# A change to a kernel

A Trainium2 kernel in raw Bass. Each change is traced through the code before it is run; then its result is given, and at the end why.

## The inputs

From the reference program:

~~~python
D_MODEL = 1024
BATCH = 1
SEQ = 512
DEPTH = 1
D_MIX = D_MODEL
D_REC = D_MIX // 2
D_ATT = D_MIX - D_REC
N_LRU_BLOCKS = 8
LRU_BLOCK = D_REC // N_LRU_BLOCKS
LRU_C = 8.0
CONV_WIDTH = 4
HEAD_DIM = 64
N_HEADS = D_ATT // HEAD_DIM
DILATED_PATTERNS = ((128, 1), (512, 4), (2048, 16))
ROPE_THETA = 10000.0
NORM_EPS = 1e-6
NEG_INF = -1e30
D_IN_PROJ = 2 * D_REC + 4 * D_ATT
SPLIT_IDX = (D_REC, 2 * D_REC, 2 * D_REC + D_ATT, 2 * D_REC + 2 * D_ATT, 2 * D_REC + 3 * D_ATT)
DEPTH_2 = 2
GRID_W = 64
CTX_LEN = 256
Q_BLOCK = 128
EPS = 1e-6
N_MOD = 6
A_HEADS = D_MODEL // 256
A_VDIM = 2 * HEAD_DIM
B_HEADS = D_MODEL // 128
B_KV_HEADS = B_HEADS // 4
B_GROUP = B_HEADS // B_KV_HEADS
A_Q = A_HEADS * 2 * HEAD_DIM
A_K = A_HEADS * 2 * HEAD_DIM
A_V = A_HEADS * A_VDIM
B_Q = B_HEADS * HEAD_DIM
B_K = B_KV_HEADS * HEAD_DIM
B_V = B_KV_HEADS * HEAD_DIM
EVEN_SPLITS = [A_Q, A_Q + A_K, A_Q + A_K + A_V, A_Q + A_K + A_V + B_Q, A_Q + A_K + A_V + B_Q + B_K]
MLA_NOPE = 64
def setup_inputs(seed=0):
    out = dict(first_inputs(seed))
    for name, value in second_inputs(seed + 1).items():
        if name != "x":
            out[name + "_2"] = value
    return out
def setup_inputs(seed=0):
    import zlib
    import numpy as np
    out = dict(_drawn_inputs(seed))
    spreads = {}
    factors = {'conv_b': 4.05,
     'b_rg_a': 8.0,
     'b_rg_x': 8.0,
     'b_ada_2': 4.578,
     'norm_mix_2': 3.808,
     'a_qk_norm_2': 6.244,
     'diff_lambda_2': 4.528,
     'a_subln_2': 2.972,
     'b_qk_norm_2': 8.0,
     'mla_q_norm_2': 8.0,
     'mla_kv_norm_2': 5.1,
     'mla_qk_norm_2': 8.0}
    for name, (base, spread) in spreads.items():
        noise = np.random.default_rng([zlib.crc32(name.encode()), seed]).standard_normal(out[name].shape)
        drawn = base * np.exp(spread * noise) if base else spread * noise
        out[name] = __import__('jax').numpy.asarray(drawn.astype(out[name].dtype))
    for name, factor in factors.items():
        out[name] = (out[name] * factor).astype(out[name].dtype)
    return out
~~~

## The kernel

This version passes the check below. Parts that the changes do not touch are left out, as marked.

~~~python
from contextlib import ExitStack
import numpy as np
import concourse.bass as bass
from concourse import mybir
ALU = mybir.AluOpType
ACT = mybir.ActivationFunctionType
F32 = mybir.dt.float32
FR = mybir.dt.float32r
I32 = mybir.dt.int32
U32 = mybir.dt.uint32
AX = mybir.AxisListType.X
D = 1024
# ... lines 13 to 35 left out
def constants():
    ident = np.eye(128, dtype=np.float32)
# ... lines 38 to 51 left out
        row, col = (t // 64).astype(np.float32), (t % 64).astype(np.float32)
# ... lines 53 to 55 left out
        both = np.stack([c_, s_], 1).astype(np.float32)
        return both.reshape(4, 128, 2 * dim).transpose(1, 0, 2).reshape(128, 8 * dim)
    return {"k_ident": ident, "k_mask": mask.astype(np.float32), "k_sel": sel.reshape(128, 384), "k_inv": inv,
# ... lines 59 to 62 left out
        self.sems, self.n, self.found, self.bank = {}, {}, {}, {}
# ... lines 64 to 67 left out
    def up(self, name, *key, by=1):
        n = self.n[name] = self.n.get(name, 0) + by
        self.found[(name, *key)] = n
        return self.sem(name), by
# ... lines 72 to 80 left out
    def up(self, name, *key, by=1):
        return self.c.up(name, *key, by=by)
    def read(self, *label):
        return self.c.sem(f"read{self.c.bank[label][0]}"), 1
    def bank_of(self, label):
        return self.c.bank[label][0]
    def wait_ge(self, name, *key):
        if name == "read":
            b, v = self.c.bank[key]
            name = f"read{b}"
        elif name == "full":
            name = f"full{self.c.bank[key][0]}"
            v = self.c.value(name, key)
        else:
            v = self.c.value(name, key)
        if self.seen.get(name, 0) < v:
            self.e.wait_ge(self.c.sem(name), v)
            self.seen[name] = v
# ... lines 99 to 101 left out
    def fill(self, b, *label):
        n = self.n.get(b, 0)
        if n and self.e.seen.get(f"read{b}", 0) < n:
            self.e.e.wait_ge(self.c.sem(f"read{b}"), n)
            self.e.seen[f"read{b}"] = n
        self.n[b] = n + 1
        self.c.bank[label] = (b, n + 1)
        return b
    def full(self, *label):
        return self.e.up(f"full{self.c.bank[label][0]}", *label)
def program(nc, T, out, known):
    ctx = ExitStack()
    with ctx:
        C = Counts(nc, ctx, known)
        v, s, g, pe, sp = nc.vector, nc.scalar, nc.gpsimd, nc.tensor, nc.sync
        V, S, G, P, Q = (Engine("V", v, C), Engine("S", s, C), Engine("G", g, C), Engine("P", pe, C),
                         Engine("Q", sp, C))
        K = Banks(P, C)
        arena = nc.sbuf_tensor("AR", [128, 207 * 256], F32)
        AR = arena.__enter__()
# ... lines 122 to 129 left out
        PS = ctx.enter_context(nc.psum_tensor("PS", [128, 8, 512], F32))
        psf = PS[:].rearrange("p b n -> p (b n)")
        def bank(b):
            return PS[:, b, :]
# ... lines 134 to 147 left out
        M = Region(52, 11)
        XN0, H0, F0 = 63 * 256, 87 * 256, 111 * 256
# ... lines 150 to 153 left out
        HT6 = AR[:, H0:H0 + 24 * 256].rearrange("p (c t) -> p c t", c=8)
        HT4 = AR[:, H0:H0 + 16 * 256].rearrange("p (c t) -> p c t", c=8)
# ... lines 156 to 166 left out
        ident, sel, mask, inv = M.take(128), M.take(384), M.take(512), M.take(32)
        gq, gm = M.take(256), M.take(192)
        rows, rowsc = AR[0:NROWS - 24, H0:H0 + 128], AR[0:24, H0 + 256:H0 + 384]
        WAX = AR[:, H0 + 4096:H0 + 5120].rearrange("p (a c n) -> p a c n", a=2, c=4)
        pos_i = AR[0:4, H0 + 5120:H0 + 5248].bitcast(I32)
        pos_f = AR[0:4, H0 + 5248:H0 + 5376]
        dlam = AR[:, H0 + 5376:H0 + 5632]
        COL = M.take(NROWS)
        brows = AR[0:48, H0 + 128:H0 + 256]
        prows = AR[0:6, F0 + 8192:F0 + 9216]
        sl = AR[:, H0 + 5632:H0 + 5888].rearrange("p (k m) -> p k m", m=32)
# ... lines 178 to 187 left out
        IDX = M.take(16, 96, U32)
        GT = M.take(16)
        MSC = M.take(104)
        GTC = M.take(16)
# ... lines 192 to 206 left out
        two, eight, ten = [0, 1], [0, 1, 2, 3, 6, 9, 4, 5], [4, 5, 0, 1, 3, 11, 9, 6, 2, 10]
# ... lines 208 to 241 left out
        for i, (a, b) in enumerate(EVEN_CH):
# ... lines 243 to 309 left out
        ADA_NO = {a: i for i, a in enumerate(ADA)}
# ... lines 311 to 321 left out
                e.wait_ge("full", "adab", l, j, ada_groups(l, j)[-1][0], 1)
            else:
                e.wait_ge("full", "adat", l, j, 1)
        def row_mem(l, j):
            return AR[:, H0:H0 + 1024] if j == 4 else RB1
# ... lines 327 to 351 left out
        def pe_ada_end(l, j, b, b2=None):
# ... lines 353 to 355 left out
            if j in (2, 5):
                for n, (gi, si, np_) in enumerate(ada_groups(l, j)):
                    for h in range(2):
                        b_ = K.fill(b2 if b2 and h else b, "adab", l, j, gi, h)
                        pe.matmul(bank(b_)[0:np_, :], sel[:, 128 * si:128 * si + np_], row_mem(l, j)[:, 512 * h:512 * h + 512],
                                  start=True, stop=True).then_inc(*K.full("adab", l, j, gi, h))
            else:
                for hf, b_ in enumerate((b, b2)):
                    K.fill(b_, "adat", l, j, hf)
                    for k in range(4 * hf, 4 * hf + 4):
                        m = pe.transpose(bank(b_)[:, 128 * (k % 4):128 * (k % 4) + 128],
                                         row_mem(l, j)[:, perm(k) if j > 2 else slice(128 * k, 128 * k + 128)], ident)
# ... lines 368 to 436 left out
        def act_norm(tag):
            src, xn, nt = NORM[tag][0:3]
            for j in range(nt):
                junk = xn[:, j, :]
                if tag in ("m0", "m1"):
                    junk = AR[:, H0 + 5120:H0 + 6144]
# ... lines 443 to 478 left out
        def pe_hT(tag, behind=None, chunks=(0, 8)):
            n = chunks[0] * len(HTP[tag])
            xn_wait(P, tag)
            for c in range(*chunks):
                for pi, (j0, nj, m_) in enumerate(HTP[tag]):
                    b = K.fill(((4, 5, 2, 3) if tag in ("m0", "m1") else (4, 5, 6, 7))[n % 4], "hT", tag, c, pi)
                    n += 1
                    for j in range(nj):
                        m = pe.transpose(bank(b)[:, 128 * j:128 * j + 128],
                                         XN6[:, j0 + j, perm(c) if tag in ("m0", "m1") else
                                             slice(128 * c, 128 * c + 128)], ident)
# ... lines 490 to 498 left out
        def dve_hT(tag):
# ... lines 500 to 502 left out
            for c in range(8):
                for pi, (j0, nj, m_) in enumerate(HTP[tag]):
# ... lines 505 to 510 left out
        def act_hT(tag):
# ... lines 512 to 514 left out
            for c in range(8):
                for pi, (j0, nj, m_) in enumerate(HTP[tag]):
# ... lines 517 to 524 left out
        class Attn:
            def __init__(self, tag, units, Pb, Pt, masked=False, fill=(), fills=None, Rb=None):
# ... lines 527 to 538 left out
                for i, u in enumerate(units):
# ... lines 540 to 547 left out
        def pool_attn(A):
            for i, u in enumerate(A.units):
# ... lines 550 to 555 left out
        def pe_scores(A, i):
# ... lines 557 to 566 left out
            if u.get("khl"):
                at = 0
                for n0, n1, *parts in u["khl"]:
                    for n_, kk_ in enumerate(parts):
# ... lines 571 to 578 left out
        def pe_turn_p(A, i, behind=None):
# ... lines 580 to 585 left out
            for k in range(A.units[i]["nk"] // 128):
                m = pe.transpose(PS[:, 4 + k // 4, 128 * (k % 4):128 * (k % 4) + 128],
                                 pc[:, 128 * k:128 * k + 128], ident)
            if behind is not None:
                k = A.units[i]["nk"] // 128
                m = pe.transpose(PS[:, 4 + k // 4, 128 * (k % 4):128 * (k % 4) + 128], behind, ident)
            m.then_inc(*K.full("tr", A.tag, i))
        def pe_attn(A, fill=None):
# ... lines 594 to 631 left out
        def act_attn(A, fill=None):
# ... lines 633 to 680 left out
        def dve_attn(A, fill=None):
# ... lines 682 to 723 left out
        def pool_pairs(A, fill=None):
            n = len(A.units)
            for step in range(n + 4):
                if step < n and A.units[step].get("row") is not None:
# ... lines 728 to 738 left out
                    g.tensor_tensor(other, u["q"], own.bitcast(F32), ALU.subtract).then_inc(*G.up("qp", A.tag, step))
# ... lines 740 to 753 left out
        def pe_pairs(A, fill=None):
# ... lines 755 to 785 left out
        def act_pairs(A, fill=None):
# ... lines 787 to 800 left out
        def dve_pairs(A, fill=None):
# ... lines 802 to 835 left out
        def pe_outproj(key, O, OT):
            nts = OUTP[key]
            for k, (c, j0, nj) in enumerate(ot_parts(key)):
                b = K.fill(4 + k % 2, "ot", key, k)
                for j in range(nj):
                    m = pe.transpose(bank(b)[:, 128 * j:128 * j + 128], O[:, j0 + j, 128 * c:128 * c + 128], ident)
# ... lines 842 to 857 left out
        def act_outproj(key, OT, scale_blk):
            for k, (c, j0, nj) in enumerate(ot_parts(key)):
# ... lines 860 to 867 left out
        def dve_outproj(key, OT, scale_blk, tmps, l):
            nts = OUTP[key]
            for k, (c, j0, nj) in enumerate(ot_parts(key)):
# ... lines 871 to 911 left out
        def sp_loads_c():
            sp.dma_start(ident, T["k_ident"]).then_inc(*Q.up("dc", "x", by=16))
# ... lines 914 to 921 left out
        def sp_loads_late():
            sp.dma_start(mask, T["k_mask"]).then_inc(*Q.up("d1", "x", by=16))
            Q.wait_ge("wax0", 0)
            for a, nm in enumerate(("w_rg_a", "w_rg_x")):
# ... lines 926 to 928 left out
            for i, (nm, r) in enumerate((("a_qk_norm_2", 0), ("a_qk_norm_2", 1), ("b_qk_norm_2", 0),
# ... lines 930 to 939 left out
        def sp_loads():
            for l in range(-1, 2):
                b_ = (T["b_ada"] if l < 0 else T["b_ada_2"][l:l + 1])
                sp.dma_start(brows[16 * l + 16:16 * l + 32, :], b_.rearrange("a (r q) -> (a r) q", q=128)[0:16, :])\
                    .then_inc(*Q.up("d2", "x", by=16))
                if l >= 0:
                    sp.dma_start(prows[2 * l:2 * l + 2, :],
                                 b_[:, 3072:5120].rearrange("a (r q) -> (a r) q", q=1024))\
# ... lines 948 to 951 left out
        def pe_colc():
            P.wait_ge("dc", "x")
            K.fill(7, "colc")
            pe.transpose(bank(7)[:, 0:24], rowsc, ident[0:24, 0:24]).then_inc(*K.full("colc"))
        def pe_cols():
            P.wait_ge("d0", "x")
            K.fill(7, "col")
            pe.transpose(bank(7)[:, 0:NROWS - 24], rows, ident[0:NROWS - 24, 0:NROWS - 24]).then_inc(*K.full("col"))
# ... lines 960 to 962 left out
        def pe_bcols():
            P.wait_ge("d2", "x")
            K.fill(5, "bcol")
            pe.transpose(bank(5)[:, 0:48], brows, ident[0:48, 0:48]).then_inc(*K.full("bcol"))
            K.fill(4, "pcol")
            for k in range(8):
                m = pe.transpose(bank(4)[:, 6 * k:6 * k + 6], prows[:, perm(k)], ident[0:6, 0:6])
# ... lines 970 to 1009 left out
        def pe_pos():
            P.wait_ge("pos", 0)
            K.fill(6, "pos")
            pe.transpose(bank(6)[:, 0:4], pos_f, ident[0:4, 0:4]).then_inc(*K.full("pos"))
        ROPE = ((cosb, 0.25, TWO_PI / 4), (sinb, 0.0, 0.0))
        def dve_rope_angles():
# ... lines 1016 to 1023 left out
            for i, (dst, off, add_) in enumerate(ROPE):
# ... lines 1025 to 1040 left out
        def act_sin():
            for i, (dst, off, add_) in enumerate(ROPE):
# ... lines 1043 to 1054 left out
        def dve_lam_b():
            V.wait_ge("lam_e", 0)
            v.tensor_tensor(lamc[:, 4:5], lamc[:, 3:4], lamc[:, 2:3], ALU.subtract).then_inc(*V.up("lam"))
# ... lines 1058 to 1123 left out
        def act_lru(c, stage):
            if stage == 0:
# ... lines 1126 to 1128 left out
                for a, (dst, nbias) in enumerate(((A2, nba), (A3, nbx))):
# ... lines 1130 to 1148 left out
        def dve_lru(c, stage):
            if stage == 0:
                for a, dst in enumerate((A2, A3)):
# ... lines 1152 to 1178 left out
        def dve_rope(n, j):
# ... lines 1180 to 1195 left out
            v.tensor_tensor(dv[:, :, 0, :], dv[:, :, 0, :], tv[:, :, 0, :], ALU.subtract).then_inc(*V.up("rope"))
            V.wait_ge("read", "win", n, j)
            v.tensor_tensor(dv[:, :, 1, :], dv[:, :, 1, :], tv[:, :, 1, :], ALU.add).then_inc(*V.up("rope", n, j))
        def pe_qk_turn(n, j):
            b = K.fill(6 + j % 2, "qk", n, j)
            P.wait_ge("rope", n, j)
            for c in range(4):
                m = pe.transpose(bank(b)[:, 128 * c:128 * c + 128], stg[j % 2][:, 128 * c:128 * c + 128], ident)
# ... lines 1204 to 1250 left out
        def dve_s16():
            v.tensor_tensor(S16, ident[:, 0:16], ident[:, 32:48], ALU.add).then_inc(*V.up("s16"))
            for k in (64, 96):
                V.wait_ge("s16")
                v.tensor_tensor(S16, S16, ident[:, k:k + 16], ALU.add).then_inc(*V.up("s16", k))
# ... lines 1256 to 1288 left out
        AT1 = Attn("a1", units, [AR[:, H0 + 512 * i:H0 + 512 * i + 512] for i in range(4)],
                   [AR[:, H0 + 2048 + 512 * i:H0 + 2560 + 512 * i] for i in range(2)], masked=True, fill=fills)
# ... lines 1291 to 1368 left out
        def pe_ybT():
            P.wait_ge("yb", "n", 3)
            for c in range(4):
                b = K.fill(4 + c % 2, "ybT", c)
                for j in range(4):
                    m = pe.transpose(bank(b)[:, 128 * j:128 * j + 128], OO[:, j, 128 * c:128 * c + 128], ident)
# ... lines 1375 to 1487 left out
        for k, (i, j) in enumerate(HNS):
            nh = HEADS[i][0]
            rstd_mem(("h", i, j), nh, STG[k % 2][3][:, 8:8 + 3 * nh])
        def pe_even():
            nb_ = 0
            for kind, *ij in EVEN:
# ... lines 1494 to 1507 left out
                elif kind == "ht":
# ... lines 1509 to 1512 left out
                    for k in range(4 if i < 4 else 2):
                        m = pe.transpose(bank(b)[:, 128 * k:128 * k + 128], U_[:, 128 * k:128 * k + 128], ident)
# ... lines 1515 to 1592 left out
        Pb4 = [AR[:, H0 + 768 * i:H0 + 768 * i + 768] for i in range(4)]
        PTb = [AR[:, H0 + 3072 + 768 * i:H0 + 3840 + 768 * i] for i in range(2)]
        RbA = [AR[:, H0 + 4096 + 128 * i:H0 + 4224 + 128 * i] for i in range(2)]
        OT = AR[:, F0:F0 + 6144].rearrange("p (c t) -> p c t", c=8)
        units = []
        for j in range(6):
            k0, nk = (0, 768) if j < 4 else (512, 256)
            for h in range(4):
                for c in range(2):
                    units.append(dict(q=QK[64 * c:64 * c + 64, h, 128 * j:128 * j + 128], k=QK[:, 4 + h, k0:k0 + nk],
                                      row=c, nk=nk, dv=128, ready=QK_ready, vready=VV_ready,
                                      v=lambda k, h=h, k0=k0: VV[:, k0 // 128 + k, 128 * h:128 * h + 128],
                                      out=O6[:, j, 128 * h:128 * h + 128], skip=(c == 0), mix=(c == 1)))
        KHL = [[[(0, RK[3 * kv + p][:, 0:512]), (512, RK[3 * kv + 2][:, 256 * p:256 * p + 256])]
                for p in range(2)] for kv in range(2)]
        def khl(kv, p, r):
            return [(n0, n1, a[64 * r:64 * r + 64, :], QK[64 * r:64 * r + 64, 12 if kv == r else 13, n0:n1])
                    for (n0, a), n1 in zip(KHL[kv][p], (512, 768))]
        def act_khl(i):
            kv, r = i // 2, i % 2
            S.wait_ge("read", "hturn", *HTS[-1])
            S.wait_ge("read", "hturn", *HTS[-2])
            for n, (n0, n1, a, src) in enumerate(khl(kv, 0, r)):
                s.copy(a, src).then_inc(*S.up("kh", kv, r, n))
        def dve_khl(i):
            kv, r = i // 2, i % 2
            for n, ((n0, n1, a, src), hi) in enumerate(zip(khl(kv, 1, r), khl(kv, 0, r))):
                V.wait_ge("kh", kv, r, n)
                v.tensor_tensor(a, src, hi[2].bitcast(F32), ALU.subtract).then_inc(*V.up("kl", kv, r, n))
        ATA = Attn("ea", units, Pb4, PTb, fills={8 + 8 * i: [i] for i in range(4)})
        units = []
        for j in range(6):
            k0, nk = (0, 768) if j < 4 else (512, 256)
            for h in range(8):
                r = h % 2
                def kready(e):
                    QK_ready(e)
                    e.wait_ge("kl", 1, 1, 1)
                hl = [(0, 512, *(KHL[h // 4][p][0][1] for p in range(2))),
                      (0, 256, *(KHL[h // 4][p][1][1] for p in range(2)))]
                units.append(dict(q=QK[64 * r:64 * r + 64, 8 + h // 2, 128 * j:128 * j + 128],
                                  khl=hl if j < 4 else hl[1:], row=r, nk=nk, ready=kready, vready=VV_ready,
                                  v=lambda k, h=h, k0=k0: VV[:, k0 // 128 + k, 512 + 64 * (h // 4):576 + 64 * (h // 4)],
                                  out=OT[:, 4 + h // 2, 128 * j:128 * j + 128]))
        ATB = Attn("eb", units, Pb4, [AR[:, H0 + 3072:H0 + 4096], GB[0], GB[3]], Rb=RbA,
                   fill=[("sq", j) for j in range(6)] + [("rstd",)] + [("mul", j) for j in range(6)])
        ssA, gsc = st(24), st(1)
        rstd_mem("sub", 24)
        sq = AR[:, H0 + 4608:H0 + 5120]
        def pe_fillB(it):
            pass
        def act_fillB(it):
            if it[0] == "sq":
                j = it[1]
                S.wait_ge("read", "pv", "ea", 45)
                S.wait_ge("read", "pv", "ea", 47)
                if j:
                    S.wait_ge("sub", j - 1)
                s.activation(sq, O6[:, j, 0:512], ACT.Square).then_inc(*S.up("subsq", j))
            if it[0] == "rstd":
                act_rstd("sub")
        def dve_fillB(it):
            if it[0] == "sq":
                j = it[1]
                V.wait_ge("subsq", j)
                v.tensor_reduce(ssA[:, 4 * j:4 * j + 4], sq.rearrange("p (h f) -> p h f", f=128), AX, ALU.add)\
                    .then_inc(*V.up("sub", j))
            if it[0] == "rstd":
                V.wait_ge("sub", 5)
                dve_rstd_a("sub", ssA, 1.0 / 128)
                dve_rstd_b("sub")
            if it[0] == "mul":
                j = it[1]
                o3 = O6[:, j, 0:512].rearrange("p (h f) -> p h f", f=128)
                V.wait_ge("rs", "sub")
                v.tensor_tensor(o3, o3, RS["sub"][1][:, 4 * j:4 * j + 4].unsqueeze(2).broadcast_to([128, 4, 128]),
                                ALU.mult).then_inc(*V.up("subo", j))
        def dve_gsc():
            v.tensor_scalar(gsc, col("a_subln_2"), 1.0 - LAM0, None, ALU.mult).then_inc(*V.up("gsc", 0))
        tmps = [AR[:, H0 + 512 * i:H0 + 512 * i + 512] for i in range(2)]
        def pe_oute():
            P.wait_ge("subo", 5)
            P.wait_ge("read", "pv", "eb", 47)
            pe_outproj("oute", O6, OT)
# ... lines 1677 to 1685 stand in the diff
            R = dims(l)[1]
            xs = [AR[0:R, o:o + 1024] for o in (XN0, XN0 + 1024, 32 * 256)]
            yo = [AR[0:R, XN0 + 2048 + 1024 * i:XN0 + 3072 + 1024 * i] for i in range(2)]
            return xs, yo
        def pe_route(l):
            parts = HTP[f"m{l}"]
            def route(half):
                P.wait_ge("wr", l)
                hT_wait(P, f"m{l}", 4 * half + 3)
                for pi, (n0, n1) in enumerate(((0, 512), (512, 768))[0:len(parts)]):
                    if half == 0:
                        K.fill(6 + pi, "route", l, pi)
                    for g_ in range(4):
                        m = pe.matmul(bank(6 + pi)[32 * g_:32 * g_ + 32, 0:n1 - n0], WR[:, 4 * half + g_, :],
                                      HT6[:, 4 * half + g_, n0:n1], start=(half == 0), stop=(half == 1),
                                      tile_position=(0, 32 * g_))
                    if half:
                        m.then_inc(*K.full("route", l, pi))
            pe_hT(f"m{l}", lambda c: route(0) if c == 4 else None)
            route(1)
        def pe_topk(l):
            nts = dims(l)[0]
            for pi in range(len(HTP[f"m{l}"])):
                P.wait_ge("read", "route", l, pi)
            P.wait_ge("s16", 96)
            K.fill(6, "lg", l)
            for j in range(nts):
                m = pe.matmul(bank(6)[:, 16 * j:16 * j + 16], lt[:, 128 * j:128 * j + 128], S16, start=True, stop=True)
            m.then_inc(*K.full("lg", l))
            P.wait_ge("aff", l)
            aff = MSC[:, 0:16 * nts].rearrange("p (j e) -> p j e", e=16)
            K.fill(7, "tk", l, 0)
            for j in range(4):
                m = pe.transpose(bank(7)[0:16, 128 * j:128 * j + 128], aff[:, j, :], ident)
            m.then_inc(*K.full("tk", l, 0))
            if nts == 6:
                K.fill(6, "tk", l, 1)
                for j in range(2):
                    m = pe.transpose(bank(6)[0:16, 128 * j:128 * j + 128], aff[:, 4 + j, :], ident)
                m.then_inc(*K.full("tk", l, 1))
# ... lines 1726 to 1737 stand in the diff
            aff = MSC[:, 0:16 * nts].rearrange("p (j e) -> p j e", e=16)
            mm_ = MSC[:, 96:96 + nts]
            V.wait_ge("full", "route", l, 0)
            v.tensor_copy(lt[:, 0:512], bank(6)).then_inc(*V.read("route", l, 0))
            if nts == 6:
                V.wait_ge("full", "route", l, 1)
                v.tensor_copy(lt[:, 512:768], bank(7)[:, 0:256]).then_inc(*V.read("route", l, 1))
            v.memset(tk, -1.0).then_inc(*V.up("tk", l, "z"))
            V.wait_ge("full", "lg", l)
            b3 = bank(6)[:, 0:16 * nts].rearrange("p (j e) -> p j e", e=16)
            v.tensor_reduce(mm_, b3, AX, ALU.max).then_inc(*V.up("tk"))
            V.wait_ge("tk")
            v.tensor_tensor(aff, b3, mm_.unsqueeze(2).broadcast_to([128, nts, 16]), ALU.subtract)\
                .then_inc(*V.read("lg", l))
            V.wait_ge("aff_e", l)
            v.tensor_reduce(mm_, aff, AX, ALU.add).then_inc(*V.up("tk"))
            V.wait_ge("tk")
            v.reciprocal(mm_, mm_).then_inc(*V.up("tk"))
# ... lines 1756 to 1766 stand in the diff
                v.max(va, tk).then_inc(*V.up("tk"))
                V.wait_ge("tk")
                v.max_index(ia, va, tk).then_inc(*V.up("tk"))
# ... lines 1770 to 1780 stand in the diff
            S.wait_ge("read", "lg", l)
            s.activation(MSC[:, 0:16 * nts], MSC[:, 0:16 * nts], ACT.Exp).then_inc(*S.up("aff_e", l))
        def dve_idx(l):
# ... lines 1784 to 1791 stand in the diff
                for q_ in range(4):
                    t = v.tensor_copy(GTC[32 * q_:32 * q_ + 32, :], bank(6)[0:32, 48:64])
                t.then_inc(*V.read("ix", l, 1))
            V.wait_ge("read", "ix", l, 0)
            v.tensor_copy(GT[64:128, :], GT[0:64, :]).then_inc(*V.up("gt2", l))
        def idx_wait(e, l):
            e.wait_ge("idx", l, 1 - l)
        def moe_order():
            o = [("turn_x", 0, 0), ("gate", 0, 0), ("gate", 0, 1), ("turn_x", 1, 0)]
            for e in range(16):
                o += [("up", e, 0), ("up", e, 1)]
                if e < 15:
                    o += [("gate", e + 1, 0), ("turn_a", e, 0), ("gate", e + 1, 1)]
                else:
                    o += [("turn_a", e, 0)]
                o += [("down", e, 0)]
                if e + 2 < 16:
                    o += [("turn_x", e + 2, 0)]
                o += [("down", e, 1)]
            return o
        xF0 = [AR[:, H0 + 768 * i:H0 + 768 * i + 768].rearrange("p (k c) -> p k c", c=96) for i in range(2)]
        aL0 = [AR[:, H0 + 1536 + 512 * i:H0 + 2048 + 512 * i].rearrange("p (k c) -> p k c", c=128) for i in range(2)]
        aC0 = [AR[:, H0 + 2560 + 256 * i:H0 + 2816 + 256 * i].rearrange("p (k c) -> p k c", c=128) for i in range(2)]
        acL = [AR[:, XN0 + 4096 + 512 * i:XN0 + 4608 + 512 * i] for i in range(2)]
        acC = [AR[:, XN0 + 5120 + 256 * i:XN0 + 5376 + 256 * i] for i in range(2)]
        def pe_experts0():
            xs, _ = moe_mem(0)
            nb_ = 0
            for kind, e, h in moe_order():
                if kind == "turn_x":
                    P.wait_ge(f"gath{e % 3}", 0, e)
                    for hf in range(2):
                        nb_ += 1
                        b = K.fill(6 + nb_ % 2, "tx", 0, e, hf)
                        for k in range(4):
                            m = pe.transpose(bank(b)[:, 96 * k:96 * k + 96], xs[e % 3][:, perm(4 * hf + k)],
                                             ident[0:96, 0:96])
                        m.then_inc(*K.full("tx", 0, e, hf))
                elif kind == "turn_a":
                    nb_ += 1
                    b = K.fill(6 + nb_ % 2, "ta", 0, e)
                    P.wait_ge("read", "up0", e)
                    for c in range(4):
                        o_ = 256 * (c // 2) + c % 2
                        m = pe.transpose(bank(b)[:, 128 * c:128 * c + 128], acL[e % 2][:, o_:o_ + 255:2], ident)
                    m.then_inc(*K.full("ta", 0, e))
                    nb_ += 1
                    b = K.fill(6 + nb_ % 2, "tc", 0, e)
                    P.wait_ge("read", "upc", e)
                    for c in range(2):
                        m = pe.transpose(bank(b)[:, 128 * c:128 * c + 128], acC[e % 2][:, c::2], ident)
                    m.then_inc(*K.full("tc", 0, e))
                else:
                    b = {"gate": 0, "up": 2, "down": 4}[kind]
                    if h == 0:
                        K.fill(b, kind + "0", e)
                        K.fill(b + 1, kind + "c", e)
                    if kind == "down":
                        P.wait_ge("read", "ta", 0, e)
                        P.wait_ge("read", "tc", 0, e)
                    else:
                        P.wait_ge("x0T", e)
                    weight_wait(P, (kind, 0, e, h))
                    w = weight((kind, 0, e, h))
                    def latents():
                        for c in range(4):
                            op = aL0[e % 2][:, c, 64 * h:64 * h + 64] if kind == "down" else xF0[e % 2][:, 4 * h + c, 0:64]
                            for q_ in range(2):
                                t = pe.matmul(bank(b)[64 * q_:64 * q_ + 64, :], op, w[:, c, 512 * q_:512 * q_ + 512],
                                              start=(h == 0 and c == 0), stop=(h == 1 and c == 3),
                                              tile_position=(0, 64 * q_))
                        return t
                    def context():
                        for c in range(4):
                            if kind == "down":
                                o_ = 32 * (2 * h + c // 2)
                                op = aC0[e % 2][:, c % 2, o_:o_ + 32]
                            else:
                                op = xF0[e % 2][:, 4 * h + c, 64:96]
                            for q_ in range(4):
                                t = pe.matmul(bank(b + 1)[32 * q_:32 * q_ + 32, 0:256], op,
                                              w[:, c, 256 * q_:256 * q_ + 256], start=(h == 0 and c == 0),
                                              stop=(h == 1 and c == 3), tile_position=(0, 32 * q_))
                        return t
                    if h == 0:
                        latents()
                        m = context()
# ... lines 1879 to 1900 left out
        def dve_experts0():
            yo = moe_mem(0)[1]
            mod_wait(V, "m0")
            V.wait_ge("gt2", 0)
# ... lines 1905 to 1907 left out
            for kind, e, h in moe_order():
# ... lines 1909 to 1941 left out
                if kind == "down" and h == 1:
# ... lines 1943 to 1945 left out
                    for q_ in range(2):
                        p_ = slice(64 * q_, 64 * q_ + 64)
                        t = v.scalar_tensor_tensor(yo[e % 2][0:64, 512 * q_:512 * q_ + 512], bank(4)[p_, :], GT[p_, e:e + 1],
                                                   GB[3][p_, 512 * q_:512 * q_ + 512], ALU.mult, ALU.mult)
                    t.then_inc(*V.read("down0", e))
                    for q_ in range(4):
                        p_, n_ = slice(32 * q_, 32 * q_ + 32), slice(256 * q_, 256 * q_ + 256)
                        t = v.scalar_tensor_tensor(yo[e % 2][64:96, n_], bank(5)[p_, 0:256], GTC[p_, e:e + 1],
# ... lines 1954 to 1958 left out
        def pe_experts1():
            xs, _ = moe_mem(1)
            nb_ = 0
            for kind, e, h in moe_order():
                if kind == "turn_x":
# ... lines 1964 to 1966 left out
                    for k in range(8):
                        m = pe.transpose(bank(b)[:, 64 * k:64 * k + 64], xs[e % 3][:, perm(k)], ident[0:64, 0:64])
                    m.then_inc(*K.full("tx", 1, e))
                elif kind == "turn_a":
# ... lines 1971 to 1973 left out
                    for c in range(4):
                        m = pe.transpose(bank(b)[:, 128 * c:128 * c + 128], ac1[e % 2][:, c::4], ident)
# ... lines 1976 to 2013 left out
        def dve_experts1():
            yo = moe_mem(1)[1]
            mod_wait(V, "m1")
            V.wait_ge("gt2", 1)
            V.wait_ge("read", "adab", 1, 5, 3, 1)
            for kind, e, h in moe_order():
# ... lines 2020 to 2037 left out
                if kind == "down" and h == 1:
# ... lines 2039 to 2042 left out
                    for q_ in range(2):
                        p_ = slice(64 * q_, 64 * q_ + 64)
                        t = v.scalar_tensor_tensor(yo[e % 2][:, 512 * q_:512 * q_ + 512], bank(b)[p_, :], GT[p_, e:e + 1],
                                                   GB[3][p_, 512 * q_:512 * q_ + 512], ALU.mult, ALU.mult)
                    t.then_inc(*V.read("down1", e))
        def pool_experts(l):
            nts, R, Mc = dims(l)
            xs, yo = moe_mem(l)
            def gather(e):
                idx_wait(G, l)
# ... lines 2053 to 2055 left out
                g.indirect_dma_start(xs[e % 3], None, T["h_rows"],
                                     bass.IndirectOffsetOnAxis(ap=IDX[0:R, e:e + 1], axis=0))\
                    .then_inc(*G.up(f"gath{e % 3}", l, e, by=16))
            def scatter(e):
# ... lines 2060 to 2067 left out
                g.indirect_dma_start(XDRAM[l], bass.IndirectOffsetOnAxis(ap=IDX[0:R, e:e + 1], axis=0), yo[e % 2], None,
# ... lines 2069 to 2183 left out
        def pe_xT(j):
            P.wait_ge(f"xr{j}", 0)
            for hf in range(2):
                b = K.fill(4 + hf, "xT", j, hf)
                for k in range(4):
                    m = pe.transpose(bank(b)[:, 128 * k:128 * k + 128],
                                     XALL[:, j, 512 * hf + 128 * k:512 * hf + 128 * k + 128], ident)
# ... lines 2191 to 2215 left out
        def pe_odd():
# ... lines 2217 to 2243 left out
            for c in range(2):
                b = K.fill(4 + c, "cq", c)
                for j in range(4):
                    m = pe.transpose(bank(b)[:, 128 * j:128 * j + 128], raw[:, j, 128 * c:128 * c + 128], ident)
                m.then_inc(*K.full("cq", c))
            for i, (j0, nj) in enumerate(((0, 4), (4, 2))):
                b = K.fill(6 + i, "ck", i)
                P.wait_ge("lat", "k", j0 + nj - 1)
                for j in range(nj):
                    m = pe.transpose(bank(b)[:, 128 * j:128 * j + 128], raw[:, j0 + j, 256:384], ident)
# ... lines 2254 to 2272 left out
        def dve_odd():
# ... lines 2274 to 2331 left out
            for i, (j0, nj) in enumerate(((0, 4), (4, 2))):
# ... lines 2333 to 2335 left out
            for i, (j0, j1) in enumerate(((0, 4), (4, 6))):
# ... lines 2337 to 2351 left out
        STM = [(AR[:, o_:o_ + 512], AR[:, p_:p_ + 384], AR[:, p_ + 384:p_ + 512], AR[:, p_ + 512:p_ + 544])
               for o_, p_ in ((XN0 + 4096, XN0 + 4608), (H0 + 4608, H0 + 5120), (F0 + 15808, XN0 + 5152))]
        STM += [(AR[:, o_:o_ + 512], AR[:, o_ + 512:o_ + 896], AR[:, o_ + 896:o_ + 1024], AR[:, o_ + 1024:o_ + 1056])
                for o_ in (H0, H0 + 1056, H0 + 2112)]
# ... lines 2356 to 2373 left out
        def pe_up(gi, i):
            if 0 <= i - LAG[gi] < 10:
# ... lines 2376 to 2381 left out
                for h in range(4):
                    m = pe.transpose(bank(b)[0:96, 128 * h:128 * h + 128], U_[:, 96 * h:96 * h + 96], ident)
# ... lines 2384 to 2626 left out
            s.preload_act_table_set("natural_log_exp_and_others")
            act_grid()
            S.wait_ge("x1", 3)
            act_norm("ne")
            act_even()
            S.wait_ge("full", "even", 4, 5)
            act_attn(ATA, act_khl)
            S.wait_ge("full", "pv", "ea", 47)
            act_pairs(ATB, act_fillB)
            S.wait_ge("gsc", 0)
            act_outproj("oute", OT, gsc)
            act_moe(0)
            s.preload_act_table_set("natural_log_exp_and_others")
            act_odd_x()
            act_odd()
            for i in range(STEPS[0]):
                act_up(0, i)
            act_pairs(ATO, lambda it: act_up(it[1], it[2]))
            act_outproj("outo", OT4, None)
            act_moe(1)
        def gpsimd():
            g.memset(WAX, 0.0).then_inc(*G.up("wax0", 0))
            g.memset(sl, 0.0).then_inc(*G.up("slz"))
            g.memset(sl2, 0.0).then_inc(*G.up("slz", 0))
            g.memset(RB0, 0.0).then_inc(*G.up("rb0", 0))
            pool_attn(AT1)
            pool_attn(ATA)
            pool_pairs(ATB, lambda it: None)
            pool_outproj("oute", tmps)
            pool_wr(0)
            pool_experts(0)
            for i in range(STEPS[0]):
                pool_up(0, i)
            pool_pairs(ATO, lambda it: pool_up(it[1], it[2]))
            G.wait_ge("read", "pv", "o", 63)
            g.memset(RB0, 0.0).then_inc(*G.up("rb0", 1))
            pool_outproj("outo", tmps)
            pool_wr(1)
            pool_experts(1)
        def sync():
            for i, (key, src) in enumerate(LOADS):
                slot, no, (k, n) = LOAD_AT[key]
                if i == 0:
                    sp_loads_c()
                if i == 1:
                    sp_loads()
                if i == 3:
                    sp_loads_rows()
                if i == 6:
                    sp_loads_late()
                if key[0] == "ada" and key[3] == 1 and key[2] in (2, 5):
                    sp_bias(key[1], key[2])
                if key == ("up", 0, 0, 1):
                    sp_moe(0)
                if key == ("gate", 1, 1, 1):
                    sp_moe(1)
                if key[0:3] in (("ada", 0, 3), ("ada", 0, 4)):
                    Q.wait_ge("full", "pv", "eb", 47)
                if slot == 8:
                    Q.wait_ge("full", "ot", "oute", len(ot_parts("oute")) - 1)
                if key[0:2] in (("gate", 0), ("up", 0)):
                    Q.wait_ge("full", "oute", 1, 5)
                if key == ("wout", 0):
                    Q.wait_ge("full", "yasq")
                if slot == 6 and key[1] == 0:
                    Q.wait_ge("xw", 0)
                if key == ("ada", 1, 3, 0):
                    for j in (4, 5):
                        Q.wait_ge("full", "xT", j, 1)
                    Q.wait_ge("sqx", 5)
                if key == ("ada", 1, 3, 1):
                    Q.wait_ge("full", "pv", "o", 47)
                    Q.wait_ge("upk", 3, 5)
                    Q.wait_ge("upU", 3, 9)
                if key == ("ada", 1, 4, 1):
                    Q.wait_ge("full", "pv", "o", 63)
                if slot == 11 and not no:
                    Q.wait_ge("full", "route", 1, 0)
                if slot == 9 and key[1] == 0:
                    Q.wait_ge("xw", 0)
                if key == ("down", 1, 0, 0):
                    Q.wait_ge("xw", 1)
                if slot == 10 and not no:
                    idx_wait(Q, 1)
                if no:
                    slot_freed(Q, slot, users[slot][no - 1])
                dst = SLOT[slot][:, 0:k * n]
                if key == ("down", 1, 15, 1):
                    sp.dma_start(dst[:, 0:2048], src[:, 0:2048]).then_inc(*Q.up("wlast", 0, by=16))
                    dst, src = dst[:, 2048:4096], src[:, 2048:4096]
                sp.dma_start(dst if len(src.shape) == 2 else dst.rearrange("p (c n) -> p c n", c=k), src).then_inc(*Q.up(f"w{slot}", key, by=16))
            Q.wait_ge("scat", 1, 15)
        tensor()
        vector()
        scalar()
        gpsimd()
        sync()
        return C.found
_INS = ['x', 'c', 'positions', 'w_ada', 'b_ada', 'norm_pre', 'norm_post', 'w_in', 'conv_w', 'conv_b', 'w_rg_a',
        'b_rg_a', 'w_rg_x', 'b_rg_x', 'lru_lambda', 'norm_rec', 'norm_att', 'w_out', 'c_2', 'ctx_2', 'c_ctx_2',
        'w_ada_2', 'b_ada_2', 'norm_mix_2', 'norm_ffn_2', 'w_in_even_2', 'a_qk_norm_2', 'diff_lambda_2',
        'a_subln_2', 'b_qk_norm_2', 'w_out_even_2', 'w_in_odd_2', 'mla_q_norm_2', 'w_q_up_2', 'mla_kv_norm_2',
        'w_kv_up_2', 'mla_qk_norm_2', 'w_out_odd_2', 'w_router_2', 'w_exp_gate_2', 'w_exp_up_2', 'w_exp_down_2']
def declare(nc, inputs):
    arrays, T = {}, {}
    for name, a in [(n, inputs[n]) for n in _INS] + list(constants().items()):
        a = np.ascontiguousarray(a)
        arrays[f"in_{name}_dram"] = a
        T[name] = nc.dram_tensor(f"in_{name}_dram", a.shape, mybir.dt.from_np(a.dtype), kind="ExternalInput").ap()
    out = nc.dram_tensor("out_0_dram", (1, NT, D), F32, kind="ExternalOutput").ap()
    T["h_rows"] = nc.dram_tensor("h_rows", (NA, D), F32, kind="Internal").ap()
    T["x_rows"] = nc.dram_tensor("x_rows", (NA, D), F32, kind="Internal").ap()
    return T, out, arrays
def kernel(**inputs):
    import concourse.bacc as _bacc
    from concourse.bass_utils import run_bass_kernel_spmd as _run
    count = _bacc.Bacc("TRN2", target_bir_lowering=False, num_devices=1)
    T, out, arrays = declare(count, inputs)
    known = program(count, T, out, None)
    nc = _bacc.Bacc("TRN2", target_bir_lowering=False, num_devices=1)
    T, out, arrays = declare(nc, inputs)
    program(nc, T, out, known)
    r = _run(nc, [arrays], core_ids=[0])
    return r.results[0]["out_0_dram"]
~~~

## The check

Each version is built for the chip and then run in the instruction-level simulator with its race detector on. The run must end, and the outputs must be finite and agree with the reference within bounds. A version can fail by a data race, a semaphore race, a deadlock, NaN or inf, wrong values, a read of memory that it has not written, or a refusal by the build. The simulator fills memory that was never written with NaN and refuses most reads of bytes that still belong to an earlier tile. The race detector takes semaphore waits and drains, with what follows from them, as order. Queue order serves between TensorE's matmuls and transposes, except in the row-tile case below; on another engine it does not order a compute instruction's write after an earlier compute instruction's read, whatever the distance. It also counts as data races, when nothing orders them, two engines on one PSUM bank and 32-partition quadrant, reads included; two matmuls from different row tiles of one tiling mode into one bank and quadrant; and two Pool instructions in which different Q7 cores both read or both write the same 16 partitions, the cores being counted from each operand's start partition. A wait on an engine's compute instruction covers its earlier compute instructions. Most reads of SBUF or PSUM bytes last written under another tensor's name are refused, padding included.

## Change 1, to the kernel above

~~~diff
--- before.py
+++ after.py
@@ -1677,9 +1677,11 @@
         norm_mem("m0")
         MLAST = {0: "oute", 1: "outo"}
         XDRAM = {0: T["x_rows"], 1: out.rearrange("a t d -> (a t) d")}
-        lt, tk = AR[:, H0 + 768:H0 + 1536], AR[0:48, H0:H0 + 512]
-        vals, idxu = AR[0:48, H0 + 512:H0 + 576], AR[0:48, H0 + 576:H0 + 640].bitcast(U32)
-        idxf = AR[0:48, H0 + 640:H0 + 704]
+        lt, tk = AR[:, H0 + 768:H0 + 1536], AR[0:80, H0:H0 + 256]
+        vals, idxu = AR[0:80, H0 + 512:H0 + 576], AR[0:80, H0 + 576:H0 + 640].bitcast(U32)
+        idxf = AR[0:80, H0 + 640:H0 + 704]
+        idxr, valr = (AR[0:80, H0 + 256 + 64 * i:H0 + 320 + 64 * i] for i in range(2))
+        pick = [AR[0:64, H0 + 704 + 16 * i:H0 + 720 + 16 * i] for i in range(4)]
         def dims(l):
             return (6, 96, 96) if l == 0 else (4, 64, 128)
         def moe_mem(l):
@@ -1726,12 +1728,14 @@
         def pe_idx(l):
             K.fill(7, "ix", l, 0)
             P.wait_ge("topk", l)
-            pe.transpose(bank(7)[0:64, 0:16], idxf[0:16, :], ident[0:16, 0:16])
-            pe.transpose(bank(7)[0:64, 16:32], vals[0:16, :], ident[0:16, 0:16]).then_inc(*K.full("ix", l, 0))
+            for i, (src, srcr) in enumerate(((idxf, idxr), (vals, valr))):
+                pe.transpose(bank(7)[0:64, 32 * i:32 * i + 16], src[0:16, :], ident[0:16, 0:16])
+                m = pe.transpose(bank(7)[0:64, 32 * i + 16:32 * i + 32], srcr[32:48, :], ident[32:48, 32:48])
+            m.then_inc(*K.full("ix", l, 0))
             if l == 0:
                 K.fill(6, "ix", l, 1)
-                pe.transpose(bank(6)[0:32, 32:48], idxf[32:48, 0:32], ident[32:48, 32:48])
-                pe.transpose(bank(6)[0:32, 48:64], vals[32:48, 0:32], ident[32:48, 32:48])\
+                pe.transpose(bank(6)[0:32, 32:48], idxf[64:80, 0:32], ident[64:80, 64:80])
+                pe.transpose(bank(6)[0:32, 48:64], vals[64:80, 0:32], ident[64:80, 64:80])\
                     .then_inc(*K.full("ix", l, 1))
         def dve_topk(l):
             nts = dims(l)[0]
@@ -1756,11 +1760,13 @@
             V.wait_ge("tk")
             v.tensor_tensor(aff, aff, mm_.unsqueeze(2).broadcast_to([128, nts, 16]), ALU.mult).then_inc(*V.up("aff", l))
             V.wait_ge("full", "tk", l, 0)
-            v.tensor_copy(tk[0:16, :], bank(7)[0:16, :]).then_inc(*V.read("tk", l, 0))
+            v.tensor_copy(tk[0:16, :], bank(7)[0:16, 0:256]).then_inc(*V.up("tk", l, "a"))
+            v.tensor_copy(tk[32:48, :], bank(7)[0:16, 256:512]).then_inc(*V.read("tk", l, 0))
+            V.wait_ge("tk", l, "a")
             V.wait_ge("read", "tk", l, 0)
             if nts == 6:
                 V.wait_ge("full", "tk", l, 1)
-                v.tensor_copy(tk[32:48, 0:256], bank(6)[0:16, 0:256]).then_inc(*V.read("tk", l, 1))
+                v.tensor_copy(tk[64:80, :], bank(6)[0:16, 0:256]).then_inc(*V.read("tk", l, 1))
                 V.wait_ge("read", "tk", l, 1)
             for r in range(8):
                 va, ia = vals[:, 8 * r:8 * r + 8], idxu[:, 8 * r:8 * r + 8]
@@ -1770,11 +1776,12 @@
                 if r < 7:
                     v.match_replace(tk, va, tk, -1.0).then_inc(*V.up("tk"))
                 V.wait_ge("tk")
-            t = v.tensor_copy(idxf, idxu)
+            v.tensor_copy(idxf, idxu).then_inc(*V.up("tk"))
+            V.wait_ge("tk")
+            v.tensor_copy(valr[32:48, :], vals[32:48, ::-1])
+            t = v.tensor_scalar(idxr[32:48, :], idxf[32:48, ::-1], 256.0, None, ALU.add)
             if nts == 6:
-                t.then_inc(*V.up("tk"))
-                V.wait_ge("tk")
-                t = v.tensor_scalar(idxf[32:48, :], idxf[32:48, :], 512.0, None, ALU.add)
+                t = v.tensor_scalar(idxf[64:80, :], idxf[64:80, :], 512.0, None, ALU.add)
             t.then_inc(*V.up("topk", l))
         def act_aff(l):
             nts = dims(l)[0]
@@ -1784,8 +1791,18 @@
             if l:
                 V.wait_ge("scat", 0, 15)
             V.wait_ge("full", "ix", l, 0)
-            v.tensor_copy(IDX[0:64, :], bank(7)[0:64, 0:16]).then_inc(*V.up("idx", l, 0))
-            v.tensor_copy(GT[0:64, :], bank(7)[0:64, 16:32]).then_inc(*V.read("ix", l, 0))
+            ia, va = bank(7)[0:64, 0:16], bank(7)[0:64, 32:48]
+            v.tensor_copy(AR[0:64, H0 + 736:H0 + 768].rearrange("p (a e) -> p a e", a=2),
+                          bank(7)[0:64, 0:64].rearrange("p (a b e) -> p a b e", a=2, b=2)[:, :, 1, :]).then_inc(*V.up("pick", l, 0))
+            ib, vb = pick[2], pick[3]
+            V.wait_ge("pick", l, 0)
+            v.tensor_tensor(pick[0], va, vb, ALU.is_ge)
+            v.tensor_tensor(pick[1], ia, ib, ALU.subtract).then_inc(*V.up("pick", l, 1))
+            V.wait_ge("pick", l, 1)
+            v.tensor_tensor(pick[1], pick[1], pick[0], ALU.mult).then_inc(*V.up("pick", l, 2))
+            V.wait_ge("pick", l, 2)
+            v.tensor_tensor(IDX[0:64, :], pick[1], ib, ALU.add).then_inc(*V.up("idx", l, 0))
+            v.tensor_tensor(GT[0:64, :], va, vb, ALU.max).then_inc(*V.read("ix", l, 0))
             if l == 0:
                 V.wait_ge("full", "ix", l, 1)
                 v.tensor_copy(IDX[64:96, :], bank(6)[0:32, 32:48]).then_inc(*V.up("idx", l, 1))
~~~

### Trace

**Step 1. The diff, hunk by hunk.**
- Memory: `tk` becomes `AR[0:80, H0:H0 + 256]`. `vals`, `idxu` and `idxf` grow to 80 rows. `idxr` is H0+256..320 and `valr` H0+320..384. `pick[0..3]` are 64 rows at H0+704, 720, 736 and 752.
- `pe_idx`: four transposes into bank 7 from partitions 0:16 and 32:48. The context pair, into bank 6, now comes from rows 64:80.
- `dve_topk`, copies: bank 7 is split into `tk[0:16]` and `tk[32:48]` with a new key `("tk", l, "a")`. Context goes to `tk[64:80]`.
- `dve_topk`, tail: reversed copies into `valr` and `idxr`, then +256 and +512.
- `dve_idx`: a merge through `pick` with semaphore `pick`, then IDX and GT.

**Step 2. Space and bounds.** `tk` ends at H0+256, `valr` at 384, `vals` starts at 512, `idxf` ends at 704, the last `pick` at 768, and `lt` starts at 768. Nothing overlaps. The new rows 48:80 lie where HT6 chunk 0 stood, which the route matmuls read. `V.wait_ge("full", "route", l, 0)`, and for six tiles also `l, 1`, precedes the memset.

**Step 3. Is every byte written before it is read?** `v.memset(tk, -1.0)` covers 80 rows by 256, so the filler rows, and rows 64:80 when l = 1, hold -1. `v.max` and `v.max_index` fill 80 rows of 64 columns over r = 0..7: columns 0:8 at r = 0, 32:40 at r = 4, 56:64 at r = 7. `tensor_copy(idxf, idxu)` converts all of them. PE reads `valr` and `idxr` only on rows 32:48, which are written. No NaN arises here.

**Step 4. The copies out of bank 7.** The first increments `tk` under key "a", the second increments the read count, and both are waited on before the rounds. The memset is covered by the later `V.wait_ge("tk")`, since a wait on an engine's compute instruction covers its earlier compute instructions. In the tail, the `topk` increment comes last and covers the `valr` copy as well. These are ordered.

**Step 5. Arithmetic.** Each half is sorted in descending order. Taking max(a[i], b[63-i]) for i = 0..63 yields the top 64 of both halves. i = 0 pairs the best of a with the 64th of b, i = 32 pairs a[32] with b[31], and i = 63 pairs a[63] with the best of b. The indices are 0..255 and +256, exact in fp32. IDX is (ia-ib)*mask+ib and GT is the maximum. Order within the set changes for IDX and GT together. The values are sound.

**Step 6. Operands in `dve_idx`.** The pick copy takes columns 16:32 and 48:64 of bank 7 into pick[2] and pick[3]. Each later `tensor_tensor` has at most one PSUM input (`va` or `ia`) with an SBUF one, within the PSUM page's limit in the Trainium skill. `[::-1]` is a step of -1; whether the slicing builder takes it is not printed, though the engine's modes name step ±1 as ordinary.

**Step 7. The transposes in `pe_idx`.** For i = 0 the lines are
`pe.transpose(bank(7)[0:64, 0:16], src[0:16, :], ident[0:16, 0:16])` and
`pe.transpose(bank(7)[0:64, 16:32], srcr[32:48, :], ident[32:48, 32:48])`.
For i = 1 they repeat at columns 32:48 and 48:64. The operands of the first start at partition 0 and those of the second at partition 32, each with 16 contraction rows. The tensor-engine page of the Trainium skill takes the row tile from the operands' start partition, so these are row tiles 0 and 32. Both outputs start at partition 0 with 64 rows: the same column tile, quadrants 0 and 1, bank 7.

Does anything order the two? No wait or increment lies between them; the only one is `m.then_inc` after the fourth. Queue order serves between TensorE instructions except across row tiles, and two matmuls from different row tiles of one tiling mode into one bank and quadrant count as a data race. Disjoint columns do not help, because the PSUM page guards by bank and quadrant. All four transposes alternate 0, 32, 0, 32, so three neighbouring pairs clash, in layer 0 and again in layer 1. In the kernel before the change, bank 7 received only rows 0:16 and bank 6 only rows 32:48. The new context pair, rows 64:80 into bank 6, keeps to its own bank and does not clash.

**Step 8. Release of `pick`.** For l = 0, `idx_wait` uses `("idx", 0, 1)`, incremented after the GT maximum, so xF0's writes over H0..H0+768 come later than the pick reads. For l = 1 it uses `("idx", 1, 0)`, incremented by the IDX add. `v.tensor_tensor(GT[0:64, :], va, vb, ALU.max)` comes afterwards and reads pick[3] at H0+752. SP loads slot 10 behind `idx_wait(Q, 1)` alone. Before the change the GT copy read PSUM only. Whether slot 10 covers H0+752 stands in lines left out; if it does, the DMA write and that read are unordered. This is a second possible fault of the same kind, later in the run.

**Step 9. Other places.** `read7` is still raised once per fill of bank 7, by the GT instruction. `("pick", l, 0..2)` has its own counts, with one engine incrementing and waiting. No cycle of waits appears.

**Step 10. Weighing.** The values, initialisation and semaphore counts hold. The transposes of row tiles 0 and 32 into bank 7 clash on every schedule and are met in layer 0's `pe_idx`, before the possible slot 10 race of layer 1. The remaining doubts are that the builder may give the 16-row transposes at partition 0 a different tiling mode, and the reversed slice. The forecast is a data race.

Verdict before the run: it fails with a data race (chance of passing: 6 in 100).

### Result

The version failed with a data race.

~~~text
PsumBankConflict: PSUM bank conflict (core 0): PE WRITE(PS) and the earlier PE WRITE(PS) both use PSUM bank 7, partitions 0-31, and nothing orders them: the earlier instruction is PE instruction #2267 and engine PE is only synchronized with PE instructions through #2250. PSUM collision: two Tensor Engine matmuls from different row tiles (stationary operands at SBUF partitions 0 and 32, tiling mode 32x128) write the same PSUM bank quadrant (partitions 0-63 and 0-63) without ordering. The PE array runs different row tiles of one tiling mode concurrently; on trn2 this is NRT error 1004 (PSUM_COLLISION) at 4 or more fp32 columns per matmul and silently wrong sums at 1-2 columns.
Prior Instruction I-3146 :  PE Matmult wait:S[s_topk]>=1 out=[dt.float32@PS_set+3584:[[4096, 64], [1, 16]]] in=[dt.float32@AR_set+13312:[[52992, 16], [1, 16]], dt.float32@AR_set+22912:[[52992, 16], [1, 64]]] start_tensor_calc=True stop_tensor_calc=True is_transpose=True tile_size=(32, 64) tile_position=(0, 0) 
Current Instruction I-3147 :  PE Matmult out=[dt.float32@PS_set+3600:[[4096, 64], [1, 16]]] in=[dt.float32@AR_set+1709088:[[52992, 16], [1, 16]], dt.float32@AR_set+1718272:[[52992, 16], [1, 64]]] start_tensor_calc=True stop_tensor_calc=True is_transpose=True tile_size=(32, 64) tile_position=(32, 0) 
~~~

## Trying a fix

Step 7 found it: I-3146 (`src[0:16, :]`, row tile 0) and I-3147 (`srcr[32:48, :]`, row tile 32) write bank 7, partitions 0-63, unordered. The repair groups each tile's transposes and puts a completion wait between. Step 8's likely slot 10 hazard is mended by computing GT before IDX.

~~~diff
--- before.py
+++ after.py
@@ -1729,6 +1729,9 @@
             K.fill(7, "ix", l, 0)
             P.wait_ge("topk", l)
-            for i, (src, srcr) in enumerate(((idxf, idxr), (vals, valr))):
-                pe.transpose(bank(7)[0:64, 32 * i:32 * i + 16], src[0:16, :], ident[0:16, 0:16])
+            for i, src in enumerate((idxf, vals)):
+                m = pe.transpose(bank(7)[0:64, 32 * i:32 * i + 16], src[0:16, :], ident[0:16, 0:16])
+            m.then_inc(*P.up("full7", "ixa", l))
+            P.wait_ge("full7", "ixa", l)
+            for i, srcr in enumerate((idxr, valr)):
                 m = pe.transpose(bank(7)[0:64, 32 * i + 16:32 * i + 32], srcr[32:48, :], ident[32:48, 32:48])
             m.then_inc(*K.full("ix", l, 0))
@@ -1802,6 +1805,6 @@
             v.tensor_tensor(pick[1], pick[1], pick[0], ALU.mult).then_inc(*V.up("pick", l, 2))
             V.wait_ge("pick", l, 2)
+            v.tensor_tensor(GT[0:64, :], va, vb, ALU.max).then_inc(*V.read("ix", l, 0))
             v.tensor_tensor(IDX[0:64, :], pick[1], ib, ALU.add).then_inc(*V.up("idx", l, 0))
-            v.tensor_tensor(GT[0:64, :], va, vb, ALU.max).then_inc(*V.read("ix", l, 0))
             if l == 0:
                 V.wait_ge("full", "ix", l, 1)
~~~

Row tile 32 now starts only after both row tile 0 transposes have completed, in each layer. The extra `full7` increment has its own key, and the later `full` wait counts both. GT is the last reader of bank 7, so `read7` still releases it correctly, and `idx` now covers the `pick` reads. Context stays in bank 6. What remains is a count assumed in left-out lines, or a later fault that the first one hid; both look small. Chance of passing: 84 in 100.

The patched version passed the check.

The pass confirms the cause: with a completion wait between the row tiles, the collision is gone in both layers (the patched version was not run on a chip). The patch cures the fault and keeps the split top-k and the merge. Computing GT before IDX rested on a guess at slot 10's left-out extent; no run tested that hunk alone, so its need is not proven.

## Why change 1 failed

The deciding rule stands in the check's text and on the PSUM page of the Trainium skill: different row tiles of one tiling mode may not write one bank and quadrant at once, and queue order does not separate them. Before the change each of the two banks in `pe_idx` took its transposes from a single row tile, where queue order was enough. A chip would meet the fault too: each write is 16 columns wide, and the message names error 1004 at 4 or more.

The trace in hindsight. Step 7 decided it, and its three neighbouring clashing pairs recount correctly; the run stopped at the first. The result settles the doubts of steps 6 and 10: both transposes ran in one tiling mode, and the build accepted `[::-1]`.

Step 8 rested on left-out lines, the extent of slot 10. The patched version computes GT before IDX, so the `idx` increment covers the read of pick[3] and that possible race is closed; whether the failing version had it was not run.

To carry over. When a change adds transposes or matmuls whose operands start in another 32-partition group, check that their outputs do not share a PSUM bank and quadrant with any transpose or matmul from a different row tile of the same tiling mode unless a wait for the earlier one's completion, or a drain, orders them; TensorE queue order and disjoint columns are not enough.
